# A change to a kernel

A Trainium2 kernel in Tile for eight cores. Each change is traced through the code before it is run; then its result is given, and at the end why.

## The inputs

From the reference program:

~~~python
D_MODEL = 2048
BATCH = 1
SEQ = 1024
DEPTH = 1
MIX_W = D_MODEL
ATT_W = MIX_W // 2
HEAD_DIM = 128
N_ATT_HEADS = ATT_W // HEAD_DIM
CONV_W = MIX_W // 4
CONV_TAPS = 3
POOL_W = MIX_W - ATT_W - CONV_W
POOL_WINDOWS = (2, 4, 8, 16)
POOL_GROUP = POOL_W // len(POOL_WINDOWS)
Q_BLOCK = 128
LN_EPS = 1e-5
DEEPNORM_ALPHA = (2 * DEPTH) ** 0.25
DEEPNORM_BETA = (8 * DEPTH) ** -0.25
IN_WIDTHS = (ATT_W, ATT_W, ATT_W, ATT_W, N_ATT_HEADS,
             CONV_W, CONV_W, CONV_W, CONV_W, POOL_W, POOL_W)
IN_W = sum(IN_WIDTHS)
IN_SPLITS = tuple(sum(IN_WIDTHS[:i + 1]) for i in range(len(IN_WIDTHS) - 1))
kernel_name = "hybrid_fox_shortconv_pool_deepnorm"
_drawn_inputs = setup_float32
def setup_float32(seed: int = 0) -> dict:
    key = jax.random.key(0)
    ks = jax.random.split(key, 10)
    x = jax.random.normal(ks[0], (BATCH, SEQ, D_MODEL), jnp.float32)
    w_in = jax.random.normal(ks[1], (DEPTH, D_MODEL, IN_W), jnp.float32) * D_MODEL ** -0.5
    b_f = jax.random.uniform(ks[2], (DEPTH, N_ATT_HEADS), jnp.float32, 1.0, 4.0)
    conv_w = jax.random.normal(ks[3], (DEPTH, CONV_TAPS, CONV_W), jnp.float32) * CONV_TAPS ** -0.5
    pool_w = jax.random.normal(ks[4], (DEPTH, len(POOL_WINDOWS), POOL_GROUP, POOL_GROUP),
                               jnp.float32) * POOL_GROUP ** -0.5
    pool_scale = 1.0 + 0.1 * jax.random.normal(ks[5], (DEPTH, POOL_W), jnp.float32)
    w_out = jax.random.normal(ks[6], (DEPTH, MIX_W, D_MODEL), jnp.float32) * (
        MIX_W ** -0.5 * DEEPNORM_BETA)
    ln_g = 1.0 + 0.1 * jax.random.normal(ks[7], (DEPTH, D_MODEL), jnp.float32)
    ln_b = 0.02 * jax.random.normal(ks[8], (DEPTH, D_MODEL), jnp.float32)
    return {"x": x, "w_in": w_in, "b_f": b_f, "conv_w": conv_w, "pool_w": pool_w,
            "pool_scale": pool_scale, "w_out": w_out, "ln_g": ln_g, "ln_b": ln_b}
def setup_float32(seed=0):
    import zlib
    import numpy as np
    out = dict(_drawn_inputs(seed))
    spreads = {}
    factors = {'pool_scale': 4.361, 'ln_b': 2.873}
    for name, (base, spread) in spreads.items():
        noise = np.random.default_rng([zlib.crc32(name.encode()), seed]).standard_normal(out[name].shape)
        drawn = base * np.exp(spread * noise) if base else spread * noise
        out[name] = __import__('jax').numpy.asarray(drawn.astype(out[name].dtype))
    for name, factor in factors.items():
        out[name] = (out[name] * factor).astype(out[name].dtype)
    return out
def setup_inputs():
    return {k: jnp.asarray(v).astype(jnp.bfloat16) for k, v in setup_float32(0).items()}
~~~

## The kernel

This version passes the check below.

~~~python
import numpy as np
import ml_dtypes
import concourse.bass as bass
import concourse.tile as tile
from concourse import mybir
from concourse.libnrt import (
    TRN2_NUM_CORES_PER_NODE,
    PhysicalAddress,
    get_dma_mask_from_physical,
    logical_to_physical_core_id,
)
BF = mybir.dt.bfloat16
F32 = mybir.dt.float32
ALU = mybir.AluOpType
ACTF = mybir.ActivationFunctionType
ALPHA = 2.0 ** 0.25
SCALE = 128 ** -0.5
NEG = -1.0e30
def input_shard_spec():
    return {}
def _tables():
    bf = ml_dtypes.bfloat16
    idt = np.arange(128)
    group = (idt[:, None] % 32 == idt[None, :] % 32).astype(np.float32) / 2048.0
    band = np.zeros((8, 128, 3, 128), np.float32)
    tp = idt[:, None]
    t = idt[None, :]
    for r in range(8):
        w = (2, 4, 8, 16)[r // 2]
        inw = (tp <= t) & (tp > t - w)
        band[r, :, 0] = inw / np.minimum(t + 1, w) - (tp == t)
        band[r, :, 1] = inw / float(w) - (tp == t)
        band[r, :, 2] = ((tp - 128) > t - w) / float(w)
    return group, band.reshape(8, 128, 384).astype(bf)
def kernel(tc, ins, outs):
    nc = tc.nc
    x, w_in, w_out = ins["x"], ins["w_in"], ins["w_out"]
    out = outs[0]
    grp_np, band_np = _tables()
    grp_d = nc.inline_tensor(grp_np, name="grp_tab")
    band_d = nc.inline_tensor(band_np, name="band_tab")
    nc.scalar.preload_act_table_set("natural_log_exp_and_others")
    ps = nc.sync.partition_id()
    def mm(*a, **k):
        return tc.keep_in_program_order(nc.tensor.matmul(*a, **k))
    def tp(*a, **k):
        return tc.keep_in_program_order(nc.tensor.transpose(*a, **k))
    w3 = w_in[0].rearrange("(k p) n -> p k n", p=128)
    with (
        tc.sbuf_pool(name="over", bufs=1) as ovp,
        tc.sbuf_pool(name="over2", bufs=1) as xp2,
        tc.sbuf_pool(name="const", bufs=1) as cpool,
        tc.sbuf_pool(name="work", bufs=2) as wp,
        tc.psum_pool(name="ps", bufs=1) as pp,
    ):
        yrA = [cpool.tile([128, 8, 32], BF, name=f"yrA{p}") for p in range(4)]
        yrB = [cpool.tile([128, 8, 32], BF, name=f"yrB{p}") for p in range(4)]
        ysA = [cpool.tile([128, 8, 32], BF, name=f"ysA{p}") for p in range(4)]
        ysB = [cpool.tile([128, 8, 32], BF, name=f"ysB{p}") for p in range(4)]
        xn = [xp2.tile([128, 16, 256], BF, name=f"xn{p}", offset=p * 8192) for p in range(2)]
        xg = cpool.tile([128, 8, 8, 128], BF, name="xg")
        xsrc = cpool.tile([128, 8, 128], BF, name="xsrc")
        ogs23 = {p: [cpool.tile([128, 4, 512], BF, name=f"ogs{p}_{g}") for g in range(2)] for p in (2, 3)}
        osrc = {}
        xs = [ovp.tile([128, 2048], BF, name=f"xs{b}", offset=b * 4096) for b in range(4)]
        xs_own = ovp.tile([128, 1024], BF, name="xs_own", offset=16384)
        wpu = ovp.tile([128, 16, 128], BF, name="wpu", offset=32768)
        wpuT = ovp.tile([128, 16, 128], BF, name="wpuT", offset=32768 + 4096)
        wo = [ovp.tile([128, 8, 2048], BF, name="wo0", offset=0), ovp.tile([128, 8, 2048], BF, name="wo1", offset=32768)]
        ident_t = cpool.tile([128, 128], BF, name="ident_t")
        upper_t = cpool.tile([128, 128], BF, name="upper_t")
        ones_t = cpool.tile([128, 128], BF, name="ones_t")
        mask_t = cpool.tile([128, 128], F32, name="mask_t")
        grp_t = cpool.tile([128, 128], F32, name="grp_t")
        wA = cpool.tile([128, 16, 192], BF, name="wA")
        wB = cpool.tile([128, 16, 193], BF, name="wB")
        wq = xp2.tile([128, 16, 128], BF, name="wq", offset=20480)
        wk = xp2.tile([128, 16, 128], BF, name="wk", offset=16384)
        wc1 = xp2.tile([128, 16, 128], BF, name="wc1", offset=24576)
        wc2 = xp2.tile([128, 16, 128], BF, name="wc2", offset=28672)
        pw = cpool.tile([128, 64], BF, name="pw")
        psc = cpool.tile([128, 64], BF, name="psc")
        bf_t = cpool.tile([128, 1], BF, name="bf_t")
        band = cpool.tile([128, 384], BF, name="band")
        cw = cpool.tile([128, 3], BF, name="cw")
        xres = cpool.tile([128, 4, 512], BF, name="xres")
        gb = cpool.tile([128, 2, 512], BF, name="gb")
        ident, upper, ones, maskt, grp = ident_t[:], upper_t[:], ones_t[:], mask_t[:], grp_t[:]
        idx = dict(pattern=[[-1, 128]], channel_multiplier=1, base=0)
        nc.gpsimd.memset(ident, 0.0)
        nc.gpsimd.affine_select(out=ident, in_=ident, compare_op=ALU.not_equal, fill=1.0, **idx)
        nc.gpsimd.memset(upper, 0.0)
        nc.gpsimd.affine_select(out=upper, in_=upper, compare_op=ALU.is_gt, fill=1.0, **idx)
        nc.gpsimd.memset(maskt, 0.0)
        nc.gpsimd.affine_select(out=maskt, in_=maskt, compare_op=ALU.is_ge, fill=NEG, **idx)
        def ldx(eng, b):
            eng.dma_start(out=xs[b][:], in_=x[0, b * 128:(b + 1) * 128, :])
        warm = ovp.tile([128, 512], BF, name="warm", offset=40960)
        nc.vector.memset(warm[:], 0.0)
        nc.vector.memset(ones, 1.0)
        ldx(nc.sync, 0)
        ldx(nc.sync, 1)
        for h in range(2):
            nc.sync.dma_start(out=wk[:, h * 8:h * 8 + 8], in_=w3[:, h * 8:h * 8 + 8, bass.ds(ps * 128 + 1024, 128)])
        for b in (2, 3):
            for h in range(2):
                nc.sync.dma_start(out=xs[b][:, h * 1024:h * 1024 + 1024], in_=x[0, b * 128:(b + 1) * 128, h * 1024:h * 1024 + 1024])
        for h in range(2):
            nc.sync.dma_start(out=wq[:, h * 8:h * 8 + 8], in_=w3[:, h * 8:h * 8 + 8, bass.ds(ps * 128, 128)])
        nc.sync.dma_start(out=wc1[:, :, 0:64], in_=w3[:, :, bass.ds(ps * 64 + 4616, 64)])
        nc.sync.dma_start(out=wc1[:, :, 64:128], in_=w3[:, :, bass.ds(ps * 64 + 4104, 64)])
        nc.sync.dma_start(out=wpu[:], in_=w3[:, :, bass.ds((ps // 2) * 128 + 6152, 128)])
        nc.sync.dma_start(out=pw[:], in_=ins["pool_w"][0, bass.ds(ps // 2, 1), :, bass.ds((ps % 2) * 64, 64)].rearrange("g c d -> (g c) d"))
        nc.sync.dma_start(out=psc[:], in_=ins["pool_scale"][0:1, bass.ds(ps * 64, 64)].broadcast_to([128, 64]))
        nc.sync.dma_start(out=xs_own[:], in_=x[0, bass.ds((ps // 2) * 128 + 512, 128), bass.ds((ps % 2) * 1024, 1024)])
        nc.sync.dma_start(out=wc2[:, :, 0:64], in_=w3[:, :, bass.ds(ps * 64 + 5128, 64)])
        nc.sync.dma_start(out=wc2[:, :, 64:128], in_=w3[:, :, bass.ds(ps * 64 + 5640, 64)])
        nc.sync.dma_start(out=cw[64:128, :], in_=ins["conv_w"][0, :, bass.ds(ps * 64, 64)].rearrange("j c -> c j"))
        nc.sync.dma_start(out=wA[:, :, 0:128], in_=w3[:, :, bass.ds(ps * 128 + 2048, 128)])
        nc.sync.dma_start(out=wA[:, :, 128:192], in_=w3[:, :, bass.ds(ps * 64 + 6664, 64)])
        nc.sync.dma_start(out=bf_t[:], in_=ins["b_f"][0:1, bass.ds(ps, 1)].broadcast_to([128, 1]))
        wo_att = w_out[0, 0:1024, :].rearrange("(r p) n -> p r n", p=128)
        wo_cv = w_out[0, 1024:1536, :].rearrange("(r p) n -> p r n", p=64)
        wo_pl = w_out[0, 1536:2048, :].rearrange("(r p) n -> p r n", p=64)
        xv = x[0].rearrange("(p ri) d -> ri p d", p=4)
        qT = cpool.tile([128, 1024], BF, name="qT")
        kT = cpool.tile([128, 1024], BF, name="kT")
        nat = cpool.tile([128, 8, 192], BF, name="nat")
        ncb = cpool.tile([128, 1024], F32, name="ncb")
        uT = cpool.tile([128, 1026], BF, name="uT")
        nc.vector.memset(uT[64:128, 0:2], 0.0)
        epst = cpool.tile([128, 2], F32, name="epst")
        nc.vector.memset(epst[:, 0:1], 0.0)
        nc.vector.memset(epst[:, 1:2], 1e-5)
        onet = cpool.tile([128, 1], F32, name="onet")
        nc.vector.memset(onet[:], 1.0)
        cwf = cpool.tile([128, 3], F32, name="cwf")
        ypb = [cpool.tile([128, 128], BF, name=f"ypb{i}") for i in range(2)]
        for t in ypb:
            nc.gpsimd.memset(t[:, 64:128], 0.0)
        bfn = cpool.tile([128, 1], F32, name="bfn")
        with tc.collective(
            replica_groups=[list(range(8))],
            shared_outs=[xg[:]],
            sems=1,
        ) as cc:
            def xl(b, k):
                if b < 4:
                    return xn[b // 2][:, k, (b % 2) * 128:(b % 2) * 128 + 128]
                return xg[:, 2 * (b - 4) + k // 8, k % 8, :]
            def xr(p, k):
                if p < 2:
                    return xn[p][:, k, :]
                return xg[:].rearrange("c (p b h) k i -> c p h k b i", p=2, b=2)[:, p - 2, k // 8, k % 8]
            def trx():
                pt = pp.tile([128, 8, 128], BF, name="xtown", tag="pp", bufs=3)
                for k in range(8):
                    tp(pt[:, k, :], xs_own[:, k * 128:(k + 1) * 128], ident)
                nc.vector.tensor_copy(xsrc[:, 0:4], pt[:, 0:4])
                nc.scalar.copy(xsrc[:, 4:8], pt[:, 4:8])
                inc = cc.remote_dma_broadcast_einops(xg[:].rearrange("c r k i -> c r (k i)"), xsrc[:].rearrange("c k i -> c (k i)"),
                                                     remote_sem=cc.sems[0], repeat="R p c -> S p R c")
                cc.wait_inc(cc.sems[0], inc, acquire=[xg[:]])
            def tr(b):
                p, hb = b // 2, b % 2
                for h in range(2):
                    pt = pp.tile([128, 8, 128], BF, name=f"xtp{b}_{h}", tag="pp", bufs=3)
                    for k in range(8):
                        tp(pt[:, k, :], xs[b][:, (h * 8 + k) * 128:(h * 8 + k + 1) * 128], ident)
                    dst = xn[p][:, h * 8:(h + 1) * 8, hb * 128:(hb + 1) * 128]
                    if h == 0:
                        nc.vector.tensor_copy(dst, pt[:])
                    else:
                        nc.scalar.copy(dst, pt[:])
            def foldT():
                pws = cpool.tile([128, 64], BF, name="pws")
                nc.vector.tensor_mul(pws[:], pw[:], psc[:])
                for h in range(2):
                    pt = pp.tile([128, 8, 128], BF, name=f"wpt{h}", tag="pp", bufs=3)
                    for k in range(8):
                        tp(pt[:, k, :], wpu[:, h * 8 + k, :], ident)
                    if h == 0:
                        nc.vector.tensor_copy(wpuT[:, 0:8], pt[:])
                    else:
                        nc.scalar.copy(wpuT[:, 8:16], pt[:])
                return pws
            def foldM(pws):
                for h in range(2):
                    pw_ps = pp.tile([128, 8, 64], F32, name=f"pwps{h}", tag="sm", bufs=2)
                    for k in range(8):
                        mm(pw_ps[:, k, :], lhsT=wpuT[:, h * 8 + k, :], rhs=pws[:], start=True, stop=True)
                    if h == 0:
                        nc.vector.tensor_copy(wB[:, h * 8:(h + 1) * 8, 128:192], pw_ps[:])
                    else:
                        nc.scalar.copy(wB[:, h * 8:(h + 1) * 8, 128:192], pw_ps[:])
                nc.vector.tensor_copy(bfn[:], bf_t[:])
                nc.sync.dma_start(out=wB[:, :, 192:193], in_=w3[:, :, bass.ds(ps + 4096, 1)])
                nc.sync.dma_start(out=wB[:, :, 0:128], in_=w3[:, :, bass.ds(ps * 128 + 3072, 128)])
                nc.sync.dma_start(out=band[:], in_=band_d[bass.ds(ps, 1), :, :].rearrange("r p c -> (r p) c"))
                nc.sync.dma_start(out=grp_t[:], in_=grp_d[:, :])
            def silu(dst, e, g, one):
                nc.scalar.activation(e, g, ACTF.Exp, scale=-1.0)
                nc.scalar.activation(e, e, ACTF.Ln, bias=one)
                nc.scalar.activation(e, e, ACTF.Exp, scale=-1.0)
                nc.vector.tensor_mul(dst, g, e)
            ncds, sgps, uhs, yps = {}, {}, {}, {}
            nacc = {}
            def nat_half(b, h):
                if h == 0:
                    nacc[b] = pp.tile([128, 512], F32, name=f"nat{b}", tag="pp", bufs=3)
                w, c0, c1 = ((wA, 0, 192), (wB, 192, 385))[h]
                for k in range(16):
                    mm(nacc[b][:, c0:c1], lhsT=xl(b, k), rhs=w[:, k, :], start=(k == 0), stop=(k == 15))
            def nat_mm(b):
                nat_half(b, 0)
                nat_half(b, 1)
                nat_post(b)
            def nat_post(b):
                acc = nacc[b]
                z = wp.tile([128, 1], F32, name="z")
                nc.vector.tensor_add(z[:], acc[:, 384:385], bfn[:])
                za = wp.tile([128, 1], F32, name="za")
                nc.vector.scalar_tensor_tensor(za[:], z[:], -1.0, z[:], ALU.mult, ALU.min)
                nc.scalar.activation(za[:], za[:], ACTF.Exp)
                nc.scalar.activation(za[:], za[:], ACTF.Ln, bias=onet[:])
                eg = wp.tile([128, 192], F32, name="eg")
                sgp = wp.tile([128, 192], BF, name="sgp", bufs=4)
                nc.scalar.copy(nat[:, b, 0:128], acc[:, 0:128])
                nc.scalar.copy(nat[:, b, 128:192], acc[:, 320:384])
                silu(sgp[:], eg[:], acc[:, 128:320], onet[:])
                sgps[b] = sgp
                nl = wp.tile([128, 1], F32, name="nl")
                nc.vector.tensor_scalar(nl[:], z[:], -1.0, 0.0, ALU.mult, ALU.max)
                nc.vector.tensor_add(nl[:], nl[:], za[:])
                hi = wp.tile([128, 1], BF, name="hi")
                nc.vector.tensor_copy(hi[:], nl[:])
                hif = wp.tile([128, 1], F32, name="hif")
                nc.vector.tensor_copy(hif[:], hi[:])
                lo = wp.tile([128, 1], F32, name="lo")
                nc.vector.tensor_sub(lo[:], nl[:], hif[:])
                uh = wp.tile([128, 2, 128], BF, name="uh", bufs=3)
                nc.vector.tensor_scalar(uh[:, 0], upper, hif[:], None, ALU.mult)
                nc.vector.tensor_scalar(uh[:, 1], upper, lo[:], None, ALU.mult)
                uhs[b] = uh
            def nat_p0(b):
                uh = uhs[b]
                cps = pp.tile([128, 512], F32, name=f"cps{b}", tag="sm", bufs=2)
                bd = band[:, 0:128] if b == 0 else band[:, 128:256]
                mm(cps[:, 128:192], lhsT=bd, rhs=nat[:, b, 128:192], start=True, stop=(b == 0))
                if b > 0:
                    mm(cps[:, 128:192], lhsT=band[:, 256:384], rhs=nat[:, b - 1, 128:192], start=False, stop=True)
                mm(cps[:, 0:128], lhsT=ones, rhs=uh[:, 0], start=True, stop=False)
                mm(cps[:, 0:128], lhsT=ones, rhs=uh[:, 1], start=False, stop=True)
                sl = slice(b * 128, (b + 1) * 128)
                if b == 0:
                    nc.vector.tensor_copy(ncb[:, sl], cps[:, 0:128])
                else:
                    nc.vector.tensor_scalar(ncb[:, sl], cps[:, 0:128], ncb[:, b * 128 - 1:b * 128], None, ALU.add)
                ncd = wp.tile([128, 128], F32, name="ncd", bufs=4)
                nc.vector.tensor_add(ncd[:], ncb[:, sl], maskt)
                ncds[b] = ncd
                yp = ypb[b % 2]
                nc.vector.tensor_mul(yp[:, 0:64], cps[:, 128:192], sgps[b][:, 0:64])
                yps[b] = yp
            def nat_p1(b):
                p, hb = b // 2, b % 2
                ypt = pp.tile([128, 1024], BF, name=f"ypt{b}", tag="sm", bufs=2)
                tp(ypt[:, 0:128], yps[b][:], ident)
                cp = nc.vector.tensor_copy if b == 2 else nc.scalar.copy
                cp(ysB[p][0:64, hb * 4:hb * 4 + 4, :], ypt[0:64, 0:128].rearrange("c (s i) -> c s i", s=4))
            def tproj(p, w, name, mid=None):
                acc = pp.tile([128, 512], F32, name=f"{name}{p}", tag="pp", bufs=3)
                for k in range(16):
                    mm(acc[:, 0:256], lhsT=w[:, k, :], rhs=xr(p, k), start=(k == 0), stop=(k == 15))
                    if k == 7 and mid:
                        mid()
                return acc
            def pk(p):
                acc = tproj(p, wk, "k")
                nc.scalar.copy(kT[:, p * 256:(p + 1) * 256], acc[:, 0:256])
            def pq(p):
                acc = tproj(p, wq, "q")
                nc.scalar.mul(qT[:, p * 256:(p + 1) * 256], acc[:, 0:256], SCALE)
            c1s, tgs = {}, {}
            def pc1(p):
                a1 = tproj(p, wc1, "c1")
                c1 = wp.tile([128, 256], F32, name="c1s", bufs=2)
                nc.scalar.copy(c1[:], a1[:, 0:256])
                if p == 0:
                    nc.vector.tensor_copy(cwf[64:128, :], cw[64:128, :])
                c1s[p] = c1
            def pc2(p):
                c1 = c1s[p]
                a2 = tproj(p, wc2, "c2")
                tg = wp.tile([128, 256], F32, name="tg", bufs=2)
                silu(tg[64:128], tg[64:128], a2[64:128, 0:256], onet[64:128])
                o = p * 256
                nc.vector.tensor_mul(uT[64:128, o + 2:o + 258], a2[0:64, 0:256], c1[0:64, :])
                tgs[p] = tg
            def conv(p):
                c1, tg = c1s[p], tgs[p]
                o = p * 256
                nc.vector.tensor_mul(tg[64:128], tg[64:128], c1[64:128, :])
                yc = wp.tile([128, 256], F32, name="yc", bufs=1)
                nc.vector.tensor_scalar(yc[64:128], uT[64:128, o:o + 256], cwf[64:128, 0:1], None, ALU.mult)
                for j in (1, 2):
                    nc.vector.scalar_tensor_tensor(yc[64:128], uT[64:128, o + j:o + j + 256], cwf[64:128, j:j + 1], yc[64:128],
                                                   ALU.mult, ALU.add)
                nc.vector.tensor_mul(ysB[p][64:128, :, :], yc[64:128].rearrange("c (s i) -> c s i", s=8),
                                     tg[64:128].rearrange("c (s i) -> c s i", s=8))
            prs, rrs, pTs, yas = {}, {}, {}, {}
            def a1(b):
                nk = (b + 1) * 128
                s_ps = pp.tile([128, 1024], F32, name=f"s{b}", tag="s", bufs=1)
                for c0 in range(0, nk, 512):
                    c1 = min(nk, c0 + 512)
                    mm(s_ps[:, c0:c1], lhsT=qT[:, b * 128:(b + 1) * 128], rhs=kT[:, c0:c1], start=True, stop=True)
                s_sb = wp.tile([128, 1024], F32, name="ssb")
                mx = wp.tile([128, 2], F32, name="mx")
                if b > 0:
                    nc.vector.tensor_tensor_reduce(s_sb[:, 0:b * 128], s_ps[:, 0:b * 128], ncb[:, 0:b * 128], 1.0, NEG,
                                                   ALU.add, ALU.max, mx[:, 0:1])
                nc.vector.tensor_tensor_reduce(s_sb[:, b * 128:nk], s_ps[:, b * 128:nk], ncds[b][:], 1.0,
                                               mx[:, 0:1] if b > 0 else NEG, ALU.add, ALU.max, mx[:, 1:2])
                nm = wp.tile([128, 1], F32, name="nm")
                nc.vector.tensor_scalar(nm[:], mx[:, 1:2], -1.0, None, ALU.mult)
                pr = wp.tile([128, 1024], BF, name="pr")
                rs = wp.tile([128, 1], F32, name="rs", bufs=3)
                nc.scalar.activation(pr[:, 0:nk], s_sb[:, 0:nk], ACTF.Exp, bias=nm[:], accum_out=rs[:])
                prs[b], rrs[b] = pr, rs
            def a2(b, n0=None):
                pr = prs[b]
                pT = wp.tile([128, 8, 128], BF, name="pT")
                t_ps = pp.tile([128, 8, 128], BF, name=f"pt{b}", tag="pt", bufs=1)
                for j in range(b + 1):
                    tp(t_ps[:, j, :], pr[:, j * 128:(j + 1) * 128], ident)
                n0 = n0 or (2 * b + 4) // 3
                nc.vector.tensor_copy(pT[:, 0:n0], t_ps[:, 0:n0])
                if n0 <= b:
                    nc.scalar.copy(pT[:, n0:b + 1], t_ps[:, n0:b + 1])
                pTs[b] = pT
            def a3(b):
                pT = pTs[b]
                yv = pp.tile([128, 512], F32, name=f"yv{b}", tag="sm", bufs=2)
                for j in range(b + 1):
                    mm(yv[:, 0:128], lhsT=pT[:, j, :], rhs=nat[:, j, 0:128], start=(j == 0), stop=(j == b))
                ya = wp.tile([128, 128], BF, name="ya")
                rr = wp.tile([128, 1], F32, name="rr")
                rec = nc.vector.reciprocal(rr[:], rrs[b][:])
                if b in (4, 5):
                    tc.keep_in_program_order(rec)
                nc.vector.scalar_tensor_tensor(ya[:], yv[:, 0:128], rr[:], sgps[b][:, 64:192], ALU.mult, ALU.mult)
                yas[b] = ya
            def a4(b):
                p, hb = b // 2, b % 2
                yat = pp.tile([128, 1024], BF, name=f"yat{b}", tag="sm", bufs=2)
                tp(yat[:, 0:128], yas[b][:], ident)
                nc.scalar.copy(ysA[p][:, hb * 4:hb * 4 + 4, :], yat[:, 0:128].rearrange("c (s i) -> c s i", s=4))
            incs = {}
            def send(dst, src, slot, acquire):
                inc = cc.remote_dma_broadcast_einops(dst[:], src[:], remote_sem=cc.sems[slot], rearrange="R p S c -> S p R c")
                incs[slot] = incs.get(slot, 0) + inc
                if acquire:
                    cc.wait_inc(cc.sems[slot], incs[slot], acquire=[t[:] for t in acquire])
            def sB(p):
                send(yrB[p], ysB[p], p, [yrB[p]] if p == 3 else [])
            def sA(p):
                if p < 3:
                    send(yrA[p], ysA[p], p, [yrB[p], yrA[p]])
                else:
                    send(yrA[p], ysA[p], 4, [yrA[p]])
            accs = {}
            def halves(p):
                return [slice(0, 320), slice(320, 512)] if p == 3 else [slice(0, 512)]
            def opm(p, a, mids={}):
                yr = (yrA, yrB)[a][p]
                for h, sl in enumerate(halves(p)):
                    w = sl.stop - sl.start
                    if a == 1:
                        accs[p, h] = pp.tile([128, 512], F32, name=f"op{p}_{h}", tag="pp", bufs=3)
                    for r in range(8):
                        if (h, r) in mids:
                            mids[h, r]()
                        for j in range(4):
                            mm(accs[p, h][j * 32:(j + 1) * 32, 0:w], lhsT=yr[:, r, :],
                               rhs=wo[a][:, r, j * 512 + sl.start:j * 512 + sl.stop],
                               start=(a == 1 and r == 0), stop=(a == 0 and r == 7), tile_position=(0, j * 32))
            mvs = {}
            def lna(p, hs=None):
                if p not in mvs:
                    mvs[p] = (wp.tile([128, 512], F32, name="zt"), wp.tile([128, 4], F32, name="st"))
                    osrc[p] = wp.tile([128, 512], BF, name="osrc", bufs=2)
                zt, st = mvs[p]
                for h, sl in enumerate(halves(p)):
                    if hs is not None and h not in hs:
                        continue
                    nc.vector.scalar_tensor_tensor(zt[:, sl], xres[:, p, sl], ALPHA, accs[p, h][:, 0:sl.stop - sl.start], ALU.mult, ALU.add,
                                                   accum_out=st[:, 2 * h:2 * h + 1])
                    if h == 0:
                        nc.scalar.activation(osrc[p][:, sl], zt[:, sl], ACTF.Square, accum_out=st[:, 2 * h + 1:2 * h + 2])
                    else:
                        nc.vector.scalar_tensor_tensor(osrc[p][:, sl], zt[:, sl], 1.0, zt[:, sl], ALU.mult, ALU.mult,
                                                       accum_out=st[:, 2 * h + 1:2 * h + 2])
            gps = {}
            def lng(p, h):
                if h == 0:
                    gps[p] = pp.tile([128, 512], F32, name=f"gp{p}", tag="sm", bufs=2)
                mm(gps[p][:, 0:2], lhsT=grp, rhs=mvs[p][1][:, 2 * h:2 * h + 2], start=(h == 0), stop=(h == len(halves(p)) - 1))
            def lnb(p):
                zt, gp = mvs[p][0], gps[p]
                gs = wp.tile([128, 4], F32, name="gs")
                nc.vector.tensor_add(gs[:, 0:2], gp[:, 0:2], epst[:])
                nc.vector.scalar_tensor_tensor(gs[:, 2:3], gs[:, 0:1], gs[:, 0:1], gp[:, 1:2], ALU.mult, ALU.min)
                rstd = wp.tile([128, 1], F32, name="rstd")[:]
                nc.scalar.activation(rstd, gs[:, 2:3], ACTF.Ln, bias=gs[:, 1:2], scale=-1.0)
                nc.scalar.activation(rstd, rstd, ACTF.Exp, scale=-0.5)
                nc.vector.scalar_tensor_tensor(zt[:], zt[:], gs[:, 0:1], gb[:, 0, :], ALU.subtract, ALU.mult)
                nc.vector.scalar_tensor_tensor(osrc[p][:], zt[:], rstd, gb[:, 1, :], ALU.mult, ALU.add)
            def gather(p):
                for arm in tc.SwitchCoreId([mybir.EngineType.Pool], n=2 * TRN2_NUM_CORES_PER_NODE):
                    first = arm.logical - arm.logical % 8
                    chip = [logical_to_physical_core_id(first + r, arm.node_id_4, trn_type="TRN2") for r in range(8)]
                    root = PhysicalAddress.from_phys(chip[0])
                    rank = arm.logical % 8
                    cc.remote_dma(ogs[p][rank // 4][:, rank % 4, :], osrc[p][:], remote_sem=cc.sems[5 + 2 * p + rank // 4],
                                  pid=root.pnc, routing_id=root.rid, dma_engine_mask=get_dma_mask_from_physical(chip[rank], chip[0]))
                    if rank == 0:
                        for g in range(2):
                            n = sum(bin(get_dma_mask_from_physical(c, chip[0])).count("1") for c in chip[4 * g:4 * g + 4])
                            cc.wait_inc(cc.sems[5 + 2 * p + g], n, acquire=[ogs[p][g][:]])
            def store(p):
                with tc.If(ps == 0):
                    for g in range(2):
                        r0 = p * 256 + g * 128
                        for j in range(4):
                            nc.sync.dma_start(out=out[0, r0:r0 + 128, j * 512:(j + 1) * 512].rearrange("(r i) c -> i r c", i=32),
                                              in_=ogs[p][g][j * 32:(j + 1) * 32])
            def late_loads():
                for j in range(4):
                    nc.sync.dma_start(out=xres[j * 32:(j + 1) * 32], in_=xv[bass.ds(ps * 32, 32), :, j * 512:(j + 1) * 512])
                    nc.sync.dma_start(out=gb[j * 32:(j + 1) * 32, 0, :], in_=ins["ln_g"][0:1, j * 512:(j + 1) * 512].broadcast_to([32, 512]))
                    nc.sync.dma_start(out=gb[j * 32:(j + 1) * 32, 1, :], in_=ins["ln_b"][0:1, j * 512:(j + 1) * 512].broadcast_to([32, 512]))
                for q in range(4):
                    sl = slice(q * 2, q * 2 + 2)
                    for c in (slice(0, 1024), slice(1024, 2048)):
                        nc.sync.dma_start(out=wo[1][0:64, sl, c], in_=wo_pl[:, sl, c])
                        nc.sync.dma_start(out=wo[1][64:128, sl, c], in_=wo_cv[:, sl, c])
                for q in range(4):
                    sl = slice(q * 2, q * 2 + 2)
                    for j in range(4):
                        c = slice(j * 512, j * 512 + 512)
                        nc.sync.dma_start(out=wo[0][:, sl, c], in_=wo_att[:, sl, c])
            wps = pp.tile([128, 512], F32, name="wps", tag="pp", bufs=3)
            for _ in range(9):
                mm(wps[:], lhsT=warm[:, 0:128], rhs=warm[:], start=True, stop=True)
            tr(0); tr(1); pk(0); tr(2); tr(3); pk(1); pq(0); pq(1)
            pc1(0); pws = foldT(); pc1(1); foldM(pws); pc2(0); pc2(1); trx()
            late_loads()
            nat_half(0, 0); nat_half(1, 0); nat_half(2, 0)
            nat_half(0, 1); nat_post(0); nat_half(1, 1); nat_post(1)
            conv(0)
            nat_half(2, 1); nat_post(2); nat_p0(0)
            nat_mm(3)
        ogs = {p: [xp2.tile([128, 4, 512], BF, name=f"ogs{p}_{g}", offset=p * 8192 + g * 4096) for g in range(2)] for p in (0, 1)}
        ogs.update(ogs23)
        with tc.collective(
            replica_groups=[list(range(8))],
            shared_outs=[t[:] for t in yrA + yrB + ogs[0] + ogs[1] + ogs[2] + ogs[3]],
            sems=13,
        ) as cc:
            nat_p1(0); a1(0); nat_p0(1)
            pk(2); nat_p1(1); a2(0); a1(1); nat_p0(2); conv(1)
            pq(2); nat_p1(2); a3(0); a2(1); a1(2); nat_p0(3); a4(0)
            pc1(2); nat_p1(3); a3(1); a2(2); a1(3); sB(0)
            pc2(2); a4(1); sA(0); a3(2); a2(3); sB(1)
            nat_mm(4); a4(2); a3(3); conv(2)
            nat_mm(5); a4(3); sA(1); nat_p0(4)
            pk(3); nat_p1(4); a1(4); nat_p0(5)
            pq(3); nat_p1(5); a1(5); sB(2)
            a2(4, 5); opm(0, 1); a3(4); a2(5)
            opm(0, 0); a4(4); a3(5); lna(0)
            nat_mm(6); a4(5); sA(2); lng(0, 0); lnb(0); gather(0); store(0)
            nat_mm(7); nat_p0(6); a1(6)
            pc1(3); nat_p1(6)
            pc2(3); nat_p0(7); a2(6); a1(7); conv(3)
            opm(1, 1); nat_p1(7); a3(6); sB(3)
            opm(1, 0); lna(1); a4(6); a2(7)
            opm(2, 1); a3(7); lng(1, 0)
            opm(2, 0, {(0, 4): lambda: (a4(7), sA(3))}); lnb(1); gather(1); lna(2); store(1)
            opm(3, 1, {(1, 5): lambda: lng(2, 0)}); lnb(2); gather(2)
            opm(3, 0, {(1, 0): lambda: (lna(3, [0]), store(2))}); lna(3, [1]); lng(3, 0); lng(3, 1); lnb(3); gather(3); store(3)
~~~

## The check

Each version is built for the chip and then run in the instruction-level simulator with its race detector on. The run must end, and the outputs must be finite and agree with the reference within bounds. A version can fail by a data race, a semaphore race, a deadlock, NaN or inf, wrong values, a read of memory that it has not written, or a refusal by the build. The simulator fills memory that was never written with NaN and refuses most reads of bytes that still belong to an earlier tile. Tile gives a tile its slot at its first write; tiles of one tag take their slots in the order in which the code first writes them, while other ready work may be reordered; a deadlock over slots is found when the kernel is built.

## Change 1, to the kernel above

~~~diff
--- before.py
+++ after.py
@@ -139,6 +139,7 @@
         for t in ypb:
             nc.gpsimd.memset(t[:, 64:128], 0.0)
         bfn = cpool.tile([128, 1], F32, name="bfn")
+        grpb = cpool.tile([128, 128], BF, name="grpb")
         with tc.collective(
             replica_groups=[list(range(8))],
             shared_outs=[xg[:]],
@@ -194,6 +195,7 @@
                     else:
                         nc.scalar.copy(wB[:, h * 8:(h + 1) * 8, 128:192], pw_ps[:])
                 nc.vector.tensor_copy(bfn[:], bf_t[:])
+                nc.gpsimd.tensor_copy(grpb[:], grp)
                 nc.sync.dma_start(out=wB[:, :, 192:193], in_=w3[:, :, bass.ds(ps + 4096, 1)])
                 nc.sync.dma_start(out=wB[:, :, 0:128], in_=w3[:, :, bass.ds(ps * 128 + 3072, 128)])
                 nc.sync.dma_start(out=band[:], in_=band_d[bass.ds(ps, 1), :, :].rearrange("r p c -> (r p) c"))
@@ -405,7 +407,15 @@
             def lng(p, h):
                 if h == 0:
                     gps[p] = pp.tile([128, 512], F32, name=f"gp{p}", tag="sm", bufs=2)
-                mm(gps[p][:, 0:2], lhsT=grp, rhs=mvs[p][1][:, 2 * h:2 * h + 2], start=(h == 0), stop=(h == len(halves(p)) - 1))
+                st = mvs[p][1][:, 2 * h:2 * h + 2]
+                if p == 3:
+                    mm(gps[p][:, 0:2], lhsT=grp, rhs=st, start=(h == 0), stop=(h == 1))
+                else:
+                    sp = wp.tile([128, 2, 2], BF, name="stb")
+                    nc.vector.tensor_copy(sp[:, 0], st)
+                    nc.vector.tensor_sub(sp[:, 1], st, sp[:, 0])
+                    for i in range(2):
+                        mm(gps[p][:, 0:2], lhsT=grpb[:], rhs=sp[:, i], start=(i == 0), stop=(i == 1))
             def lnb(p):
                 zt, gp = mvs[p][0], gps[p]
                 gs = wp.tile([128, 4], F32, name="gs")
~~~

### Trace

1. The diff, hunk by hunk.
   - Hunk 1 adds `grpb`, a [128, 128] BF tile in `cpool`: 256 bytes per partition, written under its own name.
   - Hunk 2 adds `nc.gpsimd.tensor_copy(grpb[:], grp)` in `foldM`, after the `bfn` copy and before the four `nc.sync.dma_start` lines.
   - Hunk 3 rewrites `lng`. For p == 3 the F32 matmul stays. For p of 0 to 2, a `wp` tile `stb` [128, 2, 2] BF takes a high and a low part of `st`, and two matmuls with `lhsT=grpb[:]` accumulate into `gps[p][:, 0:2]` (tag "sm"). No semaphore changes.

2. The p == 3 branch of `lng`. `halves(3)` has two slices, so the old `stop=(h == len(halves(p)) - 1)` is `h == 1`, the same as the new line. Calls `lng(3, 0)` and `lng(3, 1)` give start/no-stop, then no-start/stop. Nothing differs there.

3. The p < 3 branch. `halves(p)` has one slice, and the calls are `lng(0, 0)`, `lng(1, 0)`, `lng(2, 0)`, all h = 0, so `gps[p]` is allocated each time. Matmul i = 0 has start, i = 1 has stop. Both write columns 0:2 of one bank, one after another on TensorE. The second adds where the first set the bits, so the sum is grp·hi + grp·lo. That closes the accumulation.

4. Does the split keep enough precision? `group` holds 0 or 1/2048, a power of two and exact in bf16. `sp[:, 0]` is the bf16 rounding of `st`, and `sp[:, 1]` is the remainder rounded to bf16, so about 16 bits of `st` survive. For a mean and a mean square that leaves an error near 2^-17, small beside a bf16 output. Were `grpb` to hold the table, the values would be sound.

5. Operand legality. The subtraction takes one F32 and one BF input, both in SBUF and both starting at partition 0. The copy on GpSimd reads and writes SBUF only, and the Trainium skill's GPSIMD page bars only PSUM there. Both matmul operands are BF. `st` columns 0 and 1 are written by `accum_out` in `lna(p)`, which precedes `lng(p, 0)` at every call: `lna(0)` then `lng(0, 0)`, `lna(1)` then `lng(1, 0)`, `lna(2)` then `lng(2, 0)` inside `opm(3, 1, ...)`. All bytes read from `stb` are written first. No objection to the operands.

6. Slots of `stb`: `wp` has bufs=2. Three instances, p = 0, 1, 2, occur; the third waits for the matmuls of the first, which come long before. No cycle arises. Growth is 256 bytes plus two small padded slots, so the space sum is skipped.

7. Who writes `grp_t` before the new copy reads it? `grp` is `grp_t[:]`, and the tile is created with no write. The only writer in the kernel is `nc.sync.dma_start(out=grp_t[:], in_=grp_d[:, :])`, the last line of `foldM`. The new line `nc.gpsimd.tensor_copy(grpb[:], grp)` stands four DMA lines above it in the same function. `foldM(pws)` is called once, so there is no earlier trip whose DMA could have filled the tile. The memsets and selects at the top touch `ident`, `upper` and `maskt`, not `grp`.

8. Could the dependency tracking still put the load first? Dependencies follow the traced order: the copy is traced first as a reader, the DMA second as a writer. The pair is a write after a read, so the DMA is made to wait for the copy. Reordering that would have the load land first is thereby excluded. The copy therefore reads 128 × 512 bytes that nothing has written, on every schedule. It also reads a tile whose slot is given only at its first write, which has not come.

9. What would follow if the read went through: the bytes are NaN, `grpb` becomes NaN, and `lng(0, 0)` would spread it into `gps[0]`, then into `rstd` and the output rows. `lng(3, ...)` reads `grp` after the DMA and stays correct.

10. Weighing. The split matmuls, slots and dtypes hold. The one fault is the early read of `grp_t`, certain on every schedule and met in the first half of the kernel, or already as the build traces it, well before any NaN could reach an output. The forecast is a read of never-written memory, with NaN as its later consequence.

Verdict before the run: it reads memory that it has not written, or goes out of bounds (chance of passing: 3 in 100).

### Result

The version read memory that it had not written, or went out of bounds.

~~~text
concourse.bass_interp.WorkerFailure: Worker process crashed during simulation: 1 (exit code 1), 2 (exit code 1), 3 (exit code 1), 4 (exit code 1), 5 (exit code 1), 6 (exit code 1), 7 (exit code 1), 8 (exit code 1)
Worker 1 raised RuntimeError: Attempt to read data for sbuf tensor grp_t_149 (id: 43) accessed memory that's uninitialized
(The other workers' errors are in this exception's `raised`, and on stderr.)
~~~

## Trying a fix

Step 7 found this fault. Worker 1's `grp_t_149` (id: 43) is the tile `grp_t`, read uninitialized by `nc.gpsimd.tensor_copy(grpb[:], grp)`. The crash line lists workers 1 to 8. The copy has to be traced after the load from `grp_d`.

~~~diff
--- before.py
+++ after.py
@@ -196,9 +196,9 @@
                         nc.scalar.copy(wB[:, h * 8:(h + 1) * 8, 128:192], pw_ps[:])
                 nc.vector.tensor_copy(bfn[:], bf_t[:])
-                nc.gpsimd.tensor_copy(grpb[:], grp)
                 nc.sync.dma_start(out=wB[:, :, 192:193], in_=w3[:, :, bass.ds(ps + 4096, 1)])
                 nc.sync.dma_start(out=wB[:, :, 0:128], in_=w3[:, :, bass.ds(ps * 128 + 3072, 128)])
                 nc.sync.dma_start(out=band[:], in_=band_d[bass.ds(ps, 1), :, :].rearrange("r p c -> (r p) c"))
                 nc.sync.dma_start(out=grp_t[:], in_=grp_d[:, :])
+                nc.gpsimd.tensor_copy(grpb[:], grp)
             def silu(dst, e, g, one):
                 nc.scalar.activation(e, g, ACTF.Exp, scale=-1.0)
~~~

The load now precedes the copy in traced order, so the copy waits for its data and `grpb` holds 0 and 1/2048 exactly. No tile or space is added. The Pool copy now depends on one DMA that waits for no remote core, so no cycle arises. Hidden so far are the mixed F32 and BF subtraction and the two-matmul groups; both look sound, and the high and low parts keep about 16 bits. Chance of passing: 91 in 100.

The patched version passed the check.

The run confirms the cure: `grpb` is filled behind its load, and the whole change, its hi and low split included, passes in the simulator; the patched version was not run on a chip. No part of the change is given up. The copy now waits for the `grp_t` load, so Pool work queued after it can stand behind that load. No other early read of `grp_t` shows in the code.

## Why change 1 failed

The deciding rule comes from the code's order with Tile's tracking of dependencies: a read waits only for writes traced before it, and a load traced later has to wait for the read. Before the change the only reader of `grp` was the matmul in `lng`, traced long after `foldM`, which protected it.

A chip would be harmed too: the copy would take whatever bytes lay in `grp_t`, and `lng(0, 0)`, `lng(1, 0)` and `lng(2, 0)` would multiply by them (not run).

The trace in hindsight. The forecast was right, and by the real cause. Step 7 decided it by finding the sole writer of `grp_t` below the new read; step 8 added that the traced order forbids the load from coming first. The split into `sp[:, 0]` and `sp[:, 1]`, its start and stop flags and its slots stand unchanged in the patched version, so steps 3 to 6 are borne out as far as the simulator's check goes. Step 10 left open whether the build or the run would meet the read; the message came during simulation. The NaN of step 9 was never reached.

To carry over. When a change derives a new table from a loaded tile, find the line that loads the tile and check that the deriving read is written after it, since Tile orders a read only behind writes already traced.
